# A change to a kernel

A Trainium2 kernel in raw Bass. Each change is traced through the code before it is run; then its result is given, and at the end why.

## The inputs

From the reference program:

~~~python
D_MODEL = 1024
BATCH = 1
SEQ = 1024
DEPTH = 2
CHUNK = 64
EPS = 1e-6
CONV_WIDTH = 3
CONV_DIM = D_MODEL // 2
RET_HEADS = 4
RET_HEAD_DIM = (D_MODEL // 2) // RET_HEADS
RET_DIM = RET_HEADS * RET_HEAD_DIM
ROPE_THETA = 10000.0
SB_HEADS = 8
SB_HEAD_DIM = D_MODEL // SB_HEADS
SB_DIM = SB_HEADS * SB_HEAD_DIM
SB_BLOCK = 128
FFN_MULT_OF = 256
D_FF = -(-8 * D_MODEL // (3 * FFN_MULT_OF)) * FFN_MULT_OF
EVEN_IN = 3 * CONV_DIM + 4 * RET_DIM
N_EVEN = (DEPTH + 1) // 2
N_ODD = DEPTH // 2
kernel_name = 'hybrid_conv_retention_stickbreaking_adaln_trunk'
_drawn_inputs = setup_inputs
def setup_inputs(seed: int = 0) -> dict:
    key = jax.random.key(seed)
    ks = jax.random.split(key, 17)
    def nrm(k, shape, fan_in, mult=1.0):
        return jax.random.normal(k, shape, jnp.float32) * (mult * fan_in ** -0.5)
    def gain(k, shape):
        return 1.0 + 0.02 * jax.random.normal(k, shape, jnp.float32)
    return {
        'x': jax.random.normal(ks[0], (BATCH, SEQ, D_MODEL), jnp.float32),
        'c': jax.random.normal(ks[1], (BATCH, D_MODEL), jnp.float32),
        'ada_w': nrm(ks[2], (DEPTH, D_MODEL, 6 * D_MODEL), D_MODEL, 0.5),
        'ada_b': 0.02 * jax.random.normal(ks[3], (DEPTH, 6 * D_MODEL), jnp.float32),
        'norm_mix_g': gain(ks[4], (DEPTH, D_MODEL)),
        'norm_ffn_g': gain(ks[5], (DEPTH, D_MODEL)),
        'ev_w_in': nrm(ks[6], (N_EVEN, D_MODEL, EVEN_IN), D_MODEL),
        'ev_conv_w': nrm(ks[7], (N_EVEN, CONV_WIDTH, CONV_DIM), CONV_WIDTH),
        'ev_ret_norm_g': gain(ks[8], (N_EVEN, RET_DIM)),
        'ev_w_out': nrm(ks[9], (N_EVEN, CONV_DIM + RET_DIM, D_MODEL), CONV_DIM + RET_DIM),
        'od_w_qkv': nrm(ks[10], (N_ODD, D_MODEL, 3 * SB_DIM), D_MODEL),
        'od_q_norm_g': gain(ks[11], (N_ODD, SB_HEAD_DIM)),
        'od_k_norm_g': gain(ks[12], (N_ODD, SB_HEAD_DIM)),
        'od_w_out': nrm(ks[13], (N_ODD, SB_DIM, D_MODEL), SB_DIM),
        'ffn_w_gate': nrm(ks[14], (DEPTH, D_MODEL, D_FF), D_MODEL),
        'ffn_w_up': nrm(ks[15], (DEPTH, D_MODEL, D_FF), D_MODEL),
        'ffn_w_down': nrm(ks[16], (DEPTH, D_FF, D_MODEL), D_FF),
    }
def setup_inputs(seed=0):
    import zlib
    import numpy as np
    out = dict(_drawn_inputs(seed))
    spreads = {}
    factors = {'norm_mix_g': 4.834,
     'norm_ffn_g': 25.08,
     'ev_ret_norm_g': 64.0,
     'od_q_norm_g': 200.0,
     'od_k_norm_g': 200.0,
     'od_w_qkv': 4.283,
     'od_w_out': 4.28}
    for name, (base, spread) in spreads.items():
        noise = np.random.default_rng([zlib.crc32(name.encode()), seed]).standard_normal(out[name].shape)
        drawn = base * np.exp(spread * noise) if base else spread * noise
        out[name] = __import__('jax').numpy.asarray(drawn.astype(out[name].dtype))
    for name, factor in factors.items():
        out[name] = (out[name] * factor).astype(out[name].dtype)
    return out
~~~

## The kernel

This version passes the check below. Parts that the changes do not touch are left out, as marked.

~~~python
from contextlib import ExitStack
import concourse.bass as bass
from concourse import mybir
F32 = mybir.dt.float32
F32R = mybir.dt.float32r
ALU = mybir.AluOpType
ACT = mybir.ActivationFunctionType
P = 128
T = 1024
D = 1024
KT = D // P
H = 512
NH = T // H
# ... lines 14 to 19 left out
SB_HEADS = 8
# ... lines 21 to 26 left out
SLOTS = 8
RAW = 2
# ... lines 29 to 35 stand in the diff
ONE = 1
UNITS = RET_HEADS * NH
RT = 4
SB_TILES = [(h, j) for h in range(NH) for j in reversed(range(4 * h + 4))]
NT = len(SB_TILES)
# ... lines 41 to 48 left out
WRING = 8
# ... lines 50 to 73 left out
PIECES = [0, 2, 1, 1, 1, 1, 1, 1, 1, 1, 1, 1]
TAKEN = [2, 4, 6, 8, 10, NT]
# ... lines 76 to 81 stand in the diff
    ("conv", 2, dict(slab=6, step=12, misc=1, ada=4)),
    ("ret", 1, dict(slab=16, step=32, misc=len(RET_MISC), ada=32)),
# ... lines 84 to 89 left out
    ("heads", 3, dict(slab=6, step=12, misc=12)),
    ("head6", 1, dict(slab=3, step=6, misc=6)),
# ... lines 92 to 102 left out
        for name, iters, per in PHASES:
# ... lines 104 to 111 left out
    def at(self, kind, phase, i, k):
        static = self.base[phase].get(kind, 0) + k
        return static, static + i * self.per[phase].get(kind, 0)
def build(nc, a):
# ... lines 116 to 118 left out
    with ExitStack() as ctx:
        sem = lambda name: ctx.enter_context(nc.semaphore(name))
        base = (nc.sbuf_base + 63) // 64 * 64
        KB = 1024
        def at(name, off, shape, dt=F32):
            return nc.alloc_sbuf_tensor_at(name, [P] + shape, dt, offset=base + off)
        XO, HO, WO, RO, QO, CO = 0, 32 * KB, 96 * KB, 144 * KB, 152 * KB, 200 * KB
        xT = at("xT", XO, [KT, T])
        hT = [at("h_hi", HO, [NH, KT, H], F32R), at("h_lo", HO + 32 * KB, [NH, KT, H], F32R)]
# ... lines 128 to 204 left out
        s_e = [at(f"s_e{n}", (XO + 10 * KB, WO + 46 * KB)[n], [H]) for n in range(2)]
        s_s = at("s_s", XO + 12 * KB, [SRING, 2, H], F32R)
        s_w = at("s_w", XO + 24 * KB, [2, 2, H], F32R)
        s_raw = at("s_raw", WO + 32 * KB, [H])
        s_sq = at("s_sq", WO + 34 * KB, [H])
        s_r = at("s_r", WO + 36 * KB, [H])
# ... lines 211 to 217 stand in the diff
        x_junk = at("x_junk", QO, [D])
        x_col = [at(f"x_col{n}", QO + 22 * KB + 64 * n, [KT]) for n in range(4)]
# ... lines 220 to 222 left out
        psO = ctx.enter_context(nc.psum_tensor("psO", [P, H], F32))
        psM = ctx.enter_context(nc.psum_tensor("psM", [P, H], F32))
        zbank = [psZ[:, 0], psZ[:, 1], psG[:, 2]]
        s_run = psG[:, 3]
        x_root = [psO[:], psZ[:, 0]]
# ... lines 228 to 234 stand in the diff
        const_in = sem("const_in")
        x_nat_in = [sem(f"x_nat_in{n}") for n in range(NH)]
# ... lines 237 to 251 left out
        gemm_done = sem("gemm_done")
# ... lines 253 to 262 left out
        n_newt = sem("n_newt")
        n_ht = sem("n_ht")
        n_hi = sem("n_hi")
        h_ready = sem("h_ready")
# ... lines 267 to 275 stand in the diff
        ob_lo = sem("ob_lo")
        conv_stored = [sem(f"conv_stored{n}") for n in range(2)]
# ... lines 278 to 299 left out
        m_back = [sem(f"m_back{n}") for n in range(NH)]
        fx_out = sem("fx_out")
        fx_back = [sem(f"fx_back{h}") for h in range(NH)]
# ... lines 303 to 342 left out
        s_wst = sem("s_wst")
        s_pv = sem("s_pv")
        s_o_copied = sem("s_o_copied")
# ... lines 346 to 350 left out
        def G(phase, i, s):
            return C.at("step", phase, i, s)[1] + 1
# ... lines 353 to 367 left out
        def half(h):
            return slice(H * h, H * h + H)
# ... lines 370 to 391 left out
        OUT_SLOTS = {"out0": (0, 1, 2, 3, 6, 7, 4, 5), "out1": (2, 0, 1, 3, 4, 6, 7, 5)}
        def SLOT(phase, s):
            if phase in ("qkv0", "heads", "head6"):
# ... lines 395 to 398 left out
                return s % 4
            return OUT_SLOTS[phase][s] if phase in ("out0", "out1") else s
# ... lines 401 to 406 stand in the diff
                     "out0": {0: (22,), 1: (23, 24, 25, 26, 27), 2: (28,), 3: (29, 30, 31)}}
        LATER = [t for t, (h, j) in enumerate(SB_TILES) if j != 4 * h + 3]
        ADDED = [t for t, (h, j) in enumerate(SB_TILES) if j]
        def later(hd, t):
            return hd * len(LATER) + sum(u < t for u in LATER)
        def added(hd, t):
            return hd * len(ADDED) + sum(u < t for u in ADDED)
        def first(i):
            return isinstance(i, int) and i == 0
# ... lines 416 to 419 left out
        def out_freed(eng, l, slot):
            phase = f"out{l}"
            eng.wait_ge(gemm_done, G(phase, 0, 8 + OUT_SLOTS[phase].index(slot)))
# ... lines 423 to 442 left out
        def loop(eng, iters, body):
            if iters == 1:
                body(0)
            else:
                with eng.Fori(0, iters) as i:
                    body(i)
# ... lines 449 to 461 left out
        def _(sp):
            def ada(phase, i, k):
# ... lines 464 to 466 left out
                g, part = divmod(k, ADA_PIECES)
# ... lines 468 to 474 left out
            def first_ada(g):
                for q in range(2):
                    rows = w["ada_w"][0][4 * P * q:4 * P * q + 4 * P]
                    sp.dma_start(ada_first[g][:, 4 * q:4 * q + 4], cols(rows, g * 4 * P, 4 * P)).then_inc(ada_first_in[2 * g + q], 16)
# ... lines 479 to 481 left out
            def f_load(l, i, r):
# ... lines 483 to 485 left out
                else:
                    last_ = ("p4",) if r >= 2 else ("p3", "p6")
                    sp.wait_ge(fw_ready, f_prod(l, i - 1, max(f_at(i - 1, n) for n in last_) + r % 2) + 1)
                m = w["ffn_w_gate" if r % 2 == 0 else "ffn_w_up"][l]
                c = P * (2 * i + r // 2)
                sp.dma_start(f_raw[:, r].rearrange("p (k c) -> p k c", c=P), m[:, c:c + P].rearrange("(k p) c -> p k c", p=P)).then_inc(fr_in[r], 16)
            def f_spill(l, i, e):
                sp.wait_ge(fe_lo, 4 * f_turn(l, i) + e + 1)
# ... lines 494 to 496 left out
            def hid_load(l, pair):
                for n in range(2):
                    sp.wait_ge(fs_out[n], 32 * (f_turn(l, pair) + 1))
                if pair in HID_AFTER:
                    sp.wait_ge(gemm_done, G(f"ffb{l}", 0, 16 * HID_AFTER[pair] + 15))
                else:
                    sp.wait_ge(fp_done, f_prod(l, PAIRS - 1, (1, 9, 11, 3)[pair]) + 1)
                b = HID_OF[pair]
                for q in range(2):
                    sp.dma_start(hidb[b][q][:].bitcast(F32), f_dram[2 * pair:2 * pair + 2, q].rearrange("f p t -> p f t")).then_inc(fh_in[b], 16)
            def x_again(l, h):
                sp.wait_ge(fp_done, f_prod(l, PAIRS - 1, 5 if h else 7) + 1)
                sp.wait_ge(fx_out, 48 * (l + 1))
                sp.dma_start(x_old[:, 1 - h], x_dram.rearrange("k p t -> p k t")[:, :, half(h)]).then_inc(fx_back[h], 16)
            def slab_load(phase, i, s):
                static, n = C.at("slab", phase, i, s)
# ... lines 513 to 518 stand in the diff
                for i in range(PAIRS - 1):
                    if i:
                        f_spill(l, i - 1, 3)
# ... lines 522 to 531 left out
                sp.wait_ge(fw_ready, f_prod(l, i, 9) + 1)
# ... lines 533 to 535 left out
                sp.wait_ge(fe_t12, 2 * f_turn(l, i) + 2)
# ... lines 537 to 540 left out
            for phase, iters, P_ in STREAM:
                if phase in ("ffb0", "ffb1"):
                    gate_up(int(phase[-1]))
                    for s in range(2, P_):
                        for pair in HID_BEFORE.get(s, ()):
                            hid_load(int(phase[-1]), pair)
                        slab_load(phase, 0, s)
                    continue
# ... lines 549 to 554 stand in the diff
                            continue
                        if phase == "conv" and first(i) and s == 2:
                            first_ada(1)
                            first_ada(3)
                            ada("conv", 0, 0)
# ... lines 560 to 566 stand in the diff
                    loop(sp, iters, body)
            for t in range(KT):
                out_copied(sp, t)
                sp.dma_start(out[0, P * t:P * t + P, :], out_nat[t][:]).then_inc(out_done, 16)
            sp.wait_ge(out_done, 16 * KT)
        @block.gpsimd
        def _(pool):
            pool.sem_inc(slab_ready, RAW)
            def f_block(l, i, b):
                n, loc = f_prod(l, i, b), PRODUCTS * i + b
                slot, src = f_w[:, loc % WRING], f_source(i, b)
                parts = [slice(0, H // 2), slice(H // 2, H)]
                if loc < WRING:
                    source_wait(pool, l, i, b)
                    out_freed(pool, l, 2 + loc // 2)
                    for q in range(2):
                        nc.gpsimd.tensor_scalar(slot[:, 0, parts[q]], src[:, parts[q]], 1.0, 1.0, ALU.mult, ALU.mult).then_inc(fw_hi_pool, 1)
                else:
                    pool.wait_ge(fw_hi, (PRODUCTS * PAIRS - WRING) * l + loc - WRING + 1)
                for q in range(2):
                    if loc < WRING:
                        pool.wait_ge(fw_hi_pool, 2 * (WRING * l + loc) + q + 1)
                    lo = nc.gpsimd.tensor_tensor(slot[:, 1, parts[q]], src[:, parts[q]], slot[:, 0, parts[q]].bitcast(F32), ALU.subtract)
                    lo.then_inc(fw_ready if q else fw_part, 1)
            def t1_low(l, k):
                pool.wait_ge(ft_hi, 16 * l + 8 + k + 1)
                src, hi, lo = xT[:, k, half(0)], hT[0][:, 1, k], hT[1][:, 1, k]
                for q in range(2):
                    part = slice(q * H // 2, (q + 1) * H // 2)
                    got = nc.gpsimd.tensor_tensor(lo[:, part], src[:, part], hi[:, part].bitcast(F32), ALU.subtract)
                got.then_inc(ft_ready["t1"], 1)
            def gate_up(l):
                for i in range(PAIRS):
                    for b in range(PRODUCTS):
                        f_block(l, i, b)
# ... lines 602 to 607 stand in the diff
                def body(i):
                    for s in range(P_):
                        static, n = C.at("slab", phase, i, s)
                        slot, raw = slot_w(SLOT(phase, s)), w_raw[static % RAW]
                        pool.wait_ge(raw_in[static % RAW], (static // RAW + 1) * 16 + i * (P_ // RAW * 16))
                        pool.wait_ge(slab_used, n + 1 + SLOTS - WINDOW[phase][s])
                        if phase == "conv" and s == 2:
                            pool.wait_ge(ada_first_sum, KT)
                        if phase == "conv" and s == 4:
                            pool.wait_ge(ada_first_sum, KT * FIRST_ADA)
                        if phase == "out0" and s == 4:
                            pool.wait_ge(r_z, RT * UNITS)
                        if phase == "out0" and s == 5:
                            pool.wait_ge(r_pv, RT * UNITS)
                        if phase == "out0" and s == 7:
                            pool.wait_ge(r_olo, UNITS)
                            for h in range(NH):
                                pool.wait_ge(ret_stored[h], 32 * (RET_HEADS - 1))
                        if phase in ("ffb0", "ffb1") and s < 2:
                            pool.wait_ge(fw_ready, f_prod(int(phase[-1]), PAIRS, 0))
                        if phase in ("ffb0", "ffb1") and 2 <= s < 6:
                            pool.wait_ge(fp_done, f_prod(int(phase[-1]), PAIRS - 1, 2 * s + 3) + 1)
                        if phase == "out1" and s == 4:
                            pool.wait_ge(s_qk3, 12 * SB_HEADS)
# ... lines 632 to 640 stand in the diff
                            nc.gpsimd.tensor_scalar(slot[:, 0, part], raw[:, part], 1.0, 1.0, ALU.mult, ALU.mult).then_inc(hi_done, 1)
                        for q in range(QUARTERS):
                            part = slice(q * D // QUARTERS, (q + 1) * D // QUARTERS)
# ... lines 644 to 650 stand in the diff
            pe.sem_inc(slab_used, SLOTS)
            pe.sem_inc(s_pv, WPAR)
# ... lines 653 to 660 left out
            def misc(phase, i, k, mms):
                pe.wait_ge(misc_read, M(phase, i, k) - 1)
                for mm in mms:
                    got = mm()
                got.then_inc(misc_done, 1)
            def proj(phase, i, s, slab, h, src, sub=0, kts=KT, part=None, ready=None, only=None):
                b = bank(phase, s)
                static, n = C.at("slab", phase, i, slab)
                wt = slot_w(SLOT(phase, slab))
                wk = [wt[:, q].rearrange("p (k c) -> p k c", k=kts) for q in range(2)]
                ks = only if only else range(kts) if part is None else range(part * kts // 2, (part + 1) * kts // 2)
                if ks[0] == 0:
                    pe.wait_ge(bank_read[b], uses(phase, i, s))
                    pe.wait_ge(slab_ready, n + 1 + RAW)
                for k in ks:
                    if ready:
                        ready(k)
                    cs = slice(P * sub, P * sub + P)
                    mm = three(psG[:, b], [q[:, k, cs] for q in wk],
                               [q[:, h, k] for q in src], k == 0, k == kts - 1)
                if ks[-1] == kts - 1:
                    mm.then_inc(gemm_done, 1)
            def used(phase, i, s, now=False):
                if now:
                    pe.wait_ge(gemm_done, G(phase, i, s))
                    pe.sem_inc(slab_used, 1)
# ... lines 687 to 744 left out
            def conv(i):
# ... lines 746 to 792 left out
            def pv(u, t):
                n = RT * u + t
                pe.wait_ge(r_wst, ONE + 3 * n + 3)
# ... lines 796 to 800 left out
                three(psO[:, P * t:], [q[:, t, :] for q in r_v[u % 2]], [wt[:, q, P * t:] for q in range(2)],
                      t == 0 and u % 2 == 0, t == RT - 1, skip_group_check=True).then_inc(r_pv, 1)
            def ret_stat(u):
# ... lines 804 to 810 stand in the diff
                            pe.wait_ge(m_back[h], 32)
# ... lines 812 to 819 stand in the diff
                else:
                    out_piece("out0", 0, n // 2, n % 2)
# ... lines 822 to 857 left out
            def out_proj(phase, norm, begun=0):
                for h in range(NH):
                    for m in range(KT):
                        if h == 0 and m < begun:
                            continue
                        out_piece(phase, h, m)
                        if h == 1:
                            used(phase, 0, 8 + m, m == KT - 1)
                            if m == STAT:
                                norm_pe(norm, 0)
# ... lines 868 to 992 left out
            def qkv_piece(phase, i, off, n):
                e, part = divmod(n, 2)
                s, h, _ = qkv_step(phase, e)
                proj(phase, i, 2 * off + e, off + s, h, hT, part=part,
                     ready=h_wait("norm2", h) if phase == "qkv0" and s == 0 else None)
# ... lines 998 to 1024 left out
            def cum_tile(hd, t):
                h, j = SB_TILES[t]
                c0 = max(0, P * j - H * h)
                pe.wait_ge(s_sp, (hd * NT + t) * 2 + 2)
# ... lines 1029 to 1031 left out
            def run_tile(hd, t):
# ... lines 1033 to 1036 left out
                pe.wait_ge(s_er, ONE + later(hd, t + 1))
# ... lines 1038 to 1040 left out
            def pv_tile(par, hd, t, wait_v=None):
                h, j = SB_TILES[t]
                c0 = max(0, P * j - H * h)
                nt = hd * NT + t
                if t == 0:
# ... lines 1046 to 1051 stand in the diff
            def slot(hd, par, t, z_next, fill=lambda: None, misc_step=lambda: None, before=None):
                if t + 2 < NT:
                    z_tile(par, hd, t + 2)
                elif z_next:
                    z_tile(1 - par, hd + 1, t + 2 - NT)
                cum_tile(hd, t)
                fill()
                if t:
                    misc_step()
                run_tile(hd, t)
                if t:
                    pv_tile(par, hd, t - 1)
                elif before is not None:
                    pv_tile(1 - par, before, NT - 1)
                if not t:
                    misc_step()
# ... lines 1068 to 1088 left out
            for b in (2, 3):
                pe.wait_ge(bank_read[b], C.bank_base["heads"][b])
            slot(0, 0, 0, False)
            def heads(i):
                head("heads", i, 0, 0 + 2 * i, (1, 2), 0)
# ... lines 1094 to 1103 stand in the diff
                bank_wait(pe, "ffb1", 0, last_step)
            for t in range(4, KT):
                out_turn(t)
        @block.scalar
        def _(act):
# ... lines 1109 to 1117 left out
            nc.scalar.add_instruction(mybir.InstLoadActFuncSet(name=nc.get_next_instruction_name(), act_func_set_id=LN_EXP_SET))
            act.sem_inc(n_sqd, 2 * KT)
# ... lines 1120 to 1125 stand in the diff
                nc.scalar.add_instruction(mybir.InstLoadActFuncSet(name=nc.get_next_instruction_name(), act_func_set_id=n))
            def norm_hi(norm, h, k):
                l, which = divmod(int(norm[-1]), 2)
                e = KT * (2 * l + h) + k
                sh = mod[:, l * MOD + 3 * KT * which + k:l * MOD + 3 * KT * which + k + 1]
                if which:
                    act.wait_ge(fn_ht, 12 * l + k + 1)
                    fn(hT[0][:, h, k], xT[:, k, half(h)], ACT.Identity, bias=sh).then_inc(fn_hi, 1)
                    return
                act.wait_ge(n_ht, e + 1)
                fn(hT[0][:, h, k], n_t[k % 2][:], ACT.Identity, bias=sh).then_inc(n_hi, 1)
            def norm_squares(norm, h, x_wait, tiles_after=lambda m: ()):
                g = 2 * int(norm[-1]) + h
                for k in range(KT):
# ... lines 1140 to 1142 left out
                    fn(n_sq[k % 2][:], xT[:, k, half(h)], ACT.Square).then_inc(n_sqd, 1)
# ... lines 1144 to 1214 left out
            def conv(i):
# ... lines 1216 to 1232 left out
            def qk_high(u, m):
                act.wait_ge(rot, 3 * (2 * u + m) + 3)
                fn((r_q, r_k)[m][u % 2][0][:], r_t[:], ACT.Copy).then_inc(qk_hi, 1)
            def v_copy(u):
                act.wait_ge(gemm_done, G("ret", 0, 4 * u))
                fn(r_vsb[:], psG[:, bank("ret", 4 * u)], ACT.Copy).then_inc(bank_read[bank("ret", 4 * u)], 1)
            def v_high(u):
# ... lines 1240 to 1242 left out
                fn(r_v[u % 2][0][:], psM[:].rearrange("p (j c) -> p j c", c=P), ACT.Copy).then_inc(r_vhi, 1)
            def gate_silu(u):
                act.wait_ge(gemm_done, G("ret", 0, 4 * u + 3))
                fn(sg[u % 2][:], psG[:, bank("ret", 4 * u + 3)], ACT.Silu).then_inc(bank_read[bank("ret", 4 * u + 3)], 1)
            def out_high(u):
                i, h = divmod(u, NH)
                act.wait_ge(r_on, 2 * u + 2)
                if u < UNITS - 2:
                    if u:
                        act.wait_ge(ret_stored[1 - h], 32 * ((u + 1) // 2))
                    fn(r_oh[:], r_o32[:], ACT.Copy).then_inc(r_ohi, 1)
                    act.wait_ge(r_ohi, u + 1)
                    act.dma_start(m_dram[0][4 + i, :, half(h)], r_oh[:].bitcast(F32)).then_inc(ret_stored[h], 16)
                else:
                    fn(hT[0][:, h, KT - 1], r_o32[:], ACT.Copy).then_inc(r_ohi, 1)
            def out_low_store(u):
                i, h = divmod(u, NH)
                act.wait_ge(r_olo, u + 1)
                act.dma_start(m_dram[1][4 + i, :, half(h)], r_ol[:].bitcast(F32)).then_inc(ret_stored[h], 16)
            def m_reload(h):
                act.wait_ge(conv_stored[h], 32 * 4)
                act.wait_ge(ret_stored[h], 32 * (RET_HEADS - 1))
                for q in range(2):
                    act.dma_start(hT[q][:, h, 0:KT - 1].bitcast(F32), m_dram[q][0:KT - 1, :, half(h)].rearrange("k p t -> p k t")).then_inc(m_back[h], 16)
            def x_reload(m):
                act.dma_start(xT[:, m:m + 4], x_dram[m:m + 4].rearrange("k p t -> p k t")).then_inc(x_back, 16)
            def ret_phase(u):
                i, h = divmod(u, NH)
                qk_high(u, 1)
                if u:
                    out_high(u - 1)
                if u + 1 == UNITS:
                    act.wait_ge(qk_lo, 2 * UNITS)
                    x_reload(0)
# ... lines 1277 to 1281 left out
                if h == 0:
                    act.wait_ge(misc_read, RM("k", u))
                    fn(r_kn[0][:], r_u[:].rearrange("p (j c) -> p j c", c=P), ACT.Copy).then_inc(kn_hi, 1)
# ... lines 1285 to 1288 left out
                if h == 0:
                    act.wait_ge(misc_done, RM("s", u))
                    fn(r_s[0][:], psM[:, 0:P], ACT.Copy).then_inc(rs_hi, 1)
# ... lines 1292 to 1296 left out
                fn(r_osb[:], psO[:], ACT.Copy).then_inc(r_ocp, 1)
# ... lines 1298 to 1305 left out
                if h == 0:
                    act.wait_ge(qd_mul, i + 1)
                    fn(r_qd[0][:], r_u[:], ACT.Copy).then_inc(qd_hi, 1)
                elif i + 1 < RET_HEADS:
                    act.wait_ge(r_wst, ONE + 3 * RT * (u + 1))
# ... lines 1311 to 1313 left out
            for h in range(NH):
                act.wait_ge(conv_stored[h], 32 * 4)
            v_high(0)
            for u in range(UNITS):
                ret_phase(u)
# ... lines 1319 to 1339 stand in the diff
                    act.dma_start(x_dram.rearrange("k p t -> p k t")[:, ks, half(h)], xT[:, ks, half(h)]).then_inc(fx_out, 16)
                def scaled(k):
                    act.wait_ge(gain_ready, 3 + 2 * l)
                    fn(f_t2[:, k], xT[:, k, half(1)], ACT.Copy, scale=modA[:, 2 * l + 1, k:k + 1]).then_inc(ft_u, 1)
                def w_high(loc):
                    i, b = divmod(loc, PRODUCTS)
# ... lines 1346 to 1349 left out
                    fn(f_w[:, loc % WRING, 0], f_source(i, b), ACT.Copy).then_inc(fw_hi, 1)
                def first_copy(i, m):
# ... lines 1352 to 1355 left out
                    fn(f_p1[:, m], psG[:, m], ACT.Copy).then_inc(fe_p1, 1)
# ... lines 1357 to 1366 left out
                def hid_high(i, e):
# ... lines 1368 to 1374 left out
                    fn(f_stg[e % 2][0], f_hid[e % 2], ACT.Copy).then_inc(fe_hi, 1)
                def t_high(name, k):
# ... lines 1377 to 1381 left out
                    n, src, hi = {"t2": (k, f_t2[:, k], f_t["t2"][0][:, k]), "t3": (4 + k, xT[:, k, half(0)], f_t["t3"][0][:, k]),
# ... lines 1383 to 1453 left out
            def ada_load(k):
                static, n = C.at("ada", "ffb0", 0, k)
                act.wait_ge(ada_step, ADA_FREE + 2 * n - 2)
                group, part = divmod(k, ADA_PIECES)
# ... lines 1458 to 1472 left out
            def qkv_first(phase, i, off, e, head):
# ... lines 1474 to 1482 left out
                else:
                    act.wait_ge(misc_done, M(phase, i, s) - 1)
                    fn(s_vsb[:], psG[:, bank(phase, s)], ACT.Copy).then_inc(bank_read[bank(phase, s)], 1)
            def qkv_second(phase, i, off, e, par, head):
# ... lines 1487 to 1493 left out
                else:
                    fn(s_v[par][0][:, 4 * h:4 * h + 4, :], psM[:].rearrange("p (j c) -> p j c", c=P), ACT.Copy).then_inc(s_vhi, 1)
# ... lines 1496 to 1507 left out
            def weights(hd, t):
# ... lines 1509 to 1511 left out
                nt = hd * NT + t
# ... lines 1513 to 1517 left out
                act.wait_ge(s_cum, nt + 1)
                act.wait_ge(s_wst, 3 + nt * 2 - 2)
# ... lines 1520 to 1533 stand in the diff
                elif z_next:
                    soft(hd + 1, t + 2 - NT)
                before_second()
                second_step()
# ... lines 1538 to 1547 left out
            act.sem_inc(s_we, ZRING)
# ... lines 1549 to 1558 left out
            slot(0, 0, False)
            def heads(i):
                head("heads", i, 0, 0 + 2 * i, (1, 2), 0)
                head("heads", i, 3, 1 + 2 * i, (2, 2), 1)
            loop(act, 3, heads)
# ... lines 1564 to 1571 stand in the diff
                    e = 2 * t + k4
                    act.wait_ge(end_done, e + 1)
                    fn(out_nat[t][:, H * k4:H * k4 + H], end_banks[e % 4], ACT.Copy).then_inc(end_read[e % 4], 1)
        @block.vector
        def _(dve):
            V = nc.vector
            dve.sem_inc(ada_step, ADA_FREE)
            for q in (tap, r_wst):
                dve.sem_inc(q, ONE)
            dve.sem_inc(s_wst, 3)
            dve.sem_inc(s_wm, 2)
            dve.sem_inc(s_spb, 2)
            def split(o, i_, hi_sem, hi_n, lo_sem, add=None):
                V.tensor_copy(o[0], i_).then_inc(hi_sem, 1)
                dve.wait_ge(hi_sem, hi_n)
                V.tensor_tensor(o[1], i_, o[0].bitcast(F32), ALU.subtract).then_inc(lo_sem, 1)
# ... lines 1588 to 1599 left out
            def ada_cols(phase, i, mk, c):
                dve.wait_ge(misc_done, M(phase, i, mk))
                at_ = bass.ds(c, 4)
                V.tensor_tensor(mod[:, at_], psM[:, 0:4], vecA[:, at_], ALU.add).then_inc(misc_read, 1)
# ... lines 1604 to 1608 left out
            class Norm:
# ... lines 1610 to 1629 left out
                def low(self, h, k):
# ... lines 1631 to 1633 left out
                    hi, lo = hT[0][:, h, k], hT[1][:, h, k]
# ... lines 1635 to 1728 left out
                V.tensor_tensor(z, csb[h][:], psG[:, bank("conv", s)], ALU.mult).then_inc(bank_read[bank("conv", s)], 1)
# ... lines 1730 to 1754 left out
            def conv(i):
# ... lines 1756 to 1783 left out
                        V.tensor_tensor(ob[h][:], yb[h][:], psG[:, bank("conv", s)], ALU.mult).then_inc(bank_read[bank("conv", s)], 1)
# ... lines 1785 to 1808 left out
            def qk_low(u, m):
                r = 2 * u + m
                hi, lo = (r_q, r_k)[m][u % 2]
# ... lines 1812 to 1850 left out
            def out_low(u):
                i, h = divmod(u, NH)
                dve.wait_ge(r_ohi, u + 1)
                if u < UNITS - 2:
                    if u:
                        dve.wait_ge(ret_stored[1 - h], 32 * ((u + 1) // 2))
                    hi, lo = r_oh[:], r_ol[:]
                else:
                    hi, lo = hT[0][:, h, KT - 1], hT[1][:, h, KT - 1]
                V.tensor_tensor(lo, r_o32[:], hi.bitcast(F32), ALU.subtract).then_inc(r_olo, 1)
# ... lines 1861 to 1895 left out
            rotate(0, 0)
            v_low(0)
# ... lines 1898 to 1910 stand in the diff
                b = bank(phase, s)
                if s in (0, 4):
                    dve.wait_ge(x_back, 32 * l + (16 if s == 0 else 32))
                g1 = l * MOD + 2 * KT + m
                dve.wait_ge(gemm_done, G(phase, 0, s))
                V.scalar_tensor_tensor(xT[:, m, half(h)], psG[:, b], mod[:, g1:g1 + 1], xT[:, m, half(h)], ALU.mult, ALU.add).then_inc(bank_read[b], 1)
            def w_sum(l, i, n):
                (name, m), g = SUMS[n], f_turn(l, i)
# ... lines 1919 to 2003 left out
            def gate_up_dve(l):
# ... lines 2005 to 2025 left out
                def out_12(i, m):
                    dve.wait_ge(fp_done, f_prod(l, i, f_at(i, "p3") + m) + 1)
                    got = f_hid[0] if m else f_sil[2]
# ... lines 2029 to 2180 left out
            def wsplit(hd, t):
# ... lines 2182 to 2186 left out
                if t in LATER:
                    m = later(hd, t)
                    dve.wait_ge(s_er, ONE + m + 1)
# ... lines 2190 to 2192 left out
                dve.wait_ge(s_pv, nt + 1)
                split([s_w[:, t % 2, n, c0:] for n in range(2)], s_w32[:, t % 2, c0:], s_wst, 3 + nt * 2 + 1, s_wst)
            def slot(hd, t, z_next, step=lambda: None):
                wsplit(hd, t)
                if t + 2 < NT:
                    softplus(hd, t + 2)
                elif z_next:
                    softplus(hd + 1, t + 2 - NT)
                step()
# ... lines 2202 to 2214 left out
            slot(0, 0, False)
            def heads(i):
                head("heads", i, 0, 0 + 2 * i, (1, 2), 0)
                head("heads", i, 3, 1 + 2 * i, (2, 2), 1)
            loop(dve, 3, heads)
# ... lines 2220 to 2226 stand in the diff
            for t in range(4, KT):
                e = 2 * t + 1
# ... lines 2229 to 2265 left out
~~~

## The check

Each version is built for the chip and then run in the instruction-level simulator with its race detector on. The run must end, and the outputs must be finite and agree with the reference within bounds. A version can fail by a data race, a semaphore race, a deadlock, NaN or inf, wrong values, a read of memory that it has not written, or a refusal by the build. The simulator fills memory that was never written with NaN and refuses most reads of bytes that still belong to an earlier tile.

## Change 1, to the kernel above

~~~diff
--- before.py
+++ after.py
@@ -29,7 +29,6 @@
 RPAR = 3
 WPAR = 2
 QUARTERS = 4
-STG = 4
 ADA_FREE = 4
 ADA_COLS = 4 * P
 ADA_PIECES = 4
@@ -76,6 +75,8 @@
 DONE = {t: e for e, t in enumerate(TAKEN)}
 ZRING = 3
 SRING = 3
+OUT_FILL = {6: 3, 7: 3, 8: 3, 9: 3, 10: 2, 11: 2}
+BEGUN = 2
 PHASES = [
     ("start", 1, dict(step=8, misc=2)),
     ("norm0", 1, dict(misc=2)),
@@ -211,7 +212,7 @@
         s_t = at("s_t", WO + 38 * KB, [H])
         s_vsb = at("s_vsb", WO + 40 * KB, [H])
         s_osb = at("s_osb", WO + 42 * KB, [2, H])
-        o_stg = [at(f"o_stg{n}", QO + 2 * KB * n, [H]) for n in range(STG)]
+        s_osp = [[at(f"s_osp{h}{q}", WO + (24 + 4 * h + 2 * q) * KB, [H], F32R) for q in range(2)] for h in range(NH)]
         w_sp3 = at("w_split3", QO + 8 * KB, [2, 2, D], F32R)
         ada_first = [at(f"ada_first{n}", (WO + 16 * KB, HO + 48 * KB, HO + 32 * KB, WO + 32 * KB)[n], [KT, 4 * P]) for n in range(FIRST_ADA)]
         first_acc = [ada_acc, at("ada_acc1", QO + 20 * KB, [4, P])]
@@ -228,7 +229,7 @@
         x_bank = [psG[:, 3], psZ[:, 1]]
         f_dram = nc.dram_tensor("f_spill", [2 * PAIRS, 2, P, T], F32, kind="Internal").ap()
         x_dram = nc.dram_tensor("x_spill", [KT, P, T], F32, kind="Internal").ap()
-        o_dram = nc.dram_tensor("o_spill", [KT, P, T], F32, kind="Internal").ap()
+        o_dram = [nc.dram_tensor(f"o_spill{n}", [KT, P, T], F32, kind="Internal").ap() for n in range(2)]
         m_dram = [nc.dram_tensor(f"m_spill{n}", [KT, P, T], F32, kind="Internal").ap() for n in range(2)]
         sp_turn = sem("sp_turn")
         pool_turn = sem("pool_turn")
@@ -267,9 +268,11 @@
         x_out = sem("x_out")
         x_back = sem("x_back")
         o_stored = [sem(f"o_stored{n}") for n in range(2)]
-        o_back = [sem(f"o_back{n}") for n in range(STG)]
-        o_hi = sem("o_hi")
-        o_ready = sem("o_ready")
+        o_back = [sem(f"o_back{h}") for h in range(NH)]
+        o_split_hi = sem("o_split_hi")
+        o_split_part = sem("o_split_part")
+        o_split_lo = sem("o_split_lo")
+        o_last = sem("o_last")
         out_done = sem("out_done")
         tap = sem("tap")
         ob_hi = sem("ob_hi")
@@ -401,6 +404,12 @@
         def slab_ap(raw, phase, s):
             n = 2 if phase in ("ffb0", "ffb1") else KT
             return raw.rearrange("p (k c) -> p k c", k=n)
+        O_SLABS = [("heads", i, s) for i in range(3) for s in range(6)] + [("head6", 0, s) for s in range(3)] + [("out1", 0, s) for s in range(KT)]
+        O_BEFORE = {O_SLABS[3 + 3 * hd]: (hd - 1, 1) for hd in range(1, KT)}
+        O_SPLIT = {O_SLABS[3 + 3 * hd]: (hd, 0) for hd in range(KT - 1)}
+        O_AFTER = {O_SLABS[5 + 3 * hd]: (hd, 0) for hd in range(KT - 1)} | {O_SLABS[4 + 3 * hd]: (hd - 1, 1) for hd in range(1, KT)}
+        def o_event(table, phase, i, s):
+            return table.get((phase, i, s)) if isinstance(i, int) else None
         ADA_AFTER = {"conv": {0: (0,), 1: (1,), 3: (2,), 4: (3,)},
                      "ret": {1: (0, 1), 5: (2, 3), 6: (4,), 7: (5,), 8: (6,), 9: (7, 8, 9, 10, 11), 10: (12,), 11: (13,),
                              12: (14,), 13: (15, 16, 17, 18, 19), 14: (20,), 15: (21,)},
@@ -513,6 +522,15 @@
                 sp.wait_ge(slab_ready, n + 1)
                 sp.sem_inc(sp_turn, 1)
                 sp.dma_start(slab_ap(w_raw[static % RAW][:], phase, s), slab_src(phase, i, s)).then_inc(raw_in[static % RAW], 16)
+            def o_store(hd, h):
+                sp.wait_ge(o_split_lo, 2 + 2 * hd + h + 1)
+                for q in range(2):
+                    sp.dma_start(o_dram[q][hd, :, half(h)], s_osp[h][q][:].bitcast(F32)).then_inc(o_stored[h], 16)
+            def o_fetch(h):
+                sp.wait_ge(gemm_done, G("head6", 0, 5))
+                sp.wait_ge(o_stored[h], ONE + 32 * (KT - 1))
+                for q in range(2):
+                    sp.dma_start(hT[q][:, h, 0:KT - 1].bitcast(F32), o_dram[q][0:KT - 1, :, half(h)].rearrange("k p t -> p k t")).then_inc(o_back[h], 16)
             def gate_up(l):
                 for r in range(4):
                     f_load(l, 0, r)
@@ -549,6 +567,11 @@
                 def body(i):
                     for s in range(P_):
                         slab_load(phase, i, s)
+                        stored = o_event(O_AFTER, phase, i, s)
+                        if stored:
+                            o_store(*stored)
+                        if phase == "out1" and s in (2, 4):
+                            o_fetch((s - 2) // 2)
                         if phase == "conv" and first(i) and s < 2:
                             if s == 1:
                                 load_x(1)
@@ -560,7 +583,7 @@
                             ada("conv", 0, 1)
                         for k in ADA_AFTER.get(phase, {}).get(s, ()):
                             ada("ret" if phase == "out0" else phase, i, k)
-                if phase == "conv":
+                if phase in ("conv", "heads"):
                     for i in range(iters):
                         body(i)
                 else:
@@ -602,6 +625,19 @@
                         if (i, b) == (1, 1):
                             for k in range(4):
                                 t1_low(l, k)
+            def o_split(hd, h):
+                n = 2 * hd + h
+                pool.wait_ge(s_o_copied, ONE + n + 1)
+                if hd:
+                    pool.wait_ge(o_stored[h], ONE + 32 * hd)
+                hi, lo = s_osp[h]
+                parts = [slice(0, H // 2), slice(H // 2, H)]
+                for part in parts:
+                    nc.gpsimd.tensor_scalar(hi[:, part], s_osb[:, h, part], 1.0, 1.0, ALU.mult, ALU.mult).then_inc(o_split_hi, 1)
+                for q, part in enumerate(parts):
+                    pool.wait_ge(o_split_hi, 2 * n + q + 1)
+                    got = nc.gpsimd.tensor_tensor(lo[:, part], s_osb[:, h, part], hi[:, part].bitcast(F32), ALU.subtract)
+                    got.then_inc(o_split_lo if q else o_split_part, 1)
             for phase, iters, P_ in STREAM:
                 if phase in ("ffb0", "ffb1"):
                     gate_up(int(phase[-1]))
@@ -632,9 +668,13 @@
                         if phase == "out1" and s == 5:
                             pool.wait_ge(s_pv, WPAR + NT * (SB_HEADS - 1))
                         if phase == "out1" and s == 7:
+                            pool.wait_ge(s_wst, 3 + 2 * NT * SB_HEADS)
+                        earlier = o_event(O_BEFORE, phase, i, s)
+                        if earlier:
+                            o_split(*earlier)
+                        if phase == "out1" and s == 3:
                             for h in range(NH):
-                                pool.wait_ge(o_stored[h], ONE + 16 * KT)
-                            pool.wait_ge(s_wst, 3 + 2 * NT * SB_HEADS)
+                                pool.wait_ge(o_stored[h], ONE + 32 * (KT - 1))
                         pool.sem_inc(pool_turn, 1)
                         for q in range(QUARTERS):
                             part = slice(q * D // QUARTERS, (q + 1) * D // QUARTERS)
@@ -644,7 +684,14 @@
                             pool.wait_ge(hi_done, QUARTERS * n + (q + 1))
                             lo = nc.gpsimd.tensor_tensor(slot[:, 1, part], raw[:, part], slot[:, 0, part].bitcast(F32), ALU.subtract)
                             lo.then_inc(slab_ready if q == QUARTERS - 1 else lo_part, 1)
-                loop(pool, iters, body)
+                        later_ = o_event(O_SPLIT, phase, i, s)
+                        if later_:
+                            o_split(*later_)
+                if phase == "heads":
+                    for i in range(iters):
+                        body(i)
+                else:
+                    loop(pool, iters, body)
         last = lambda phase: C.base[phase]["step"]
         @block.tensor
         def _(pe):
@@ -804,7 +851,7 @@
                 pe.wait_ge(r_ocp, 2 * u + 2)
                 misc("ret", 0, RET_MISC.index(("stat", u)), [lambda: nc.tensor.matmul(
                     psM[:], ones_head, r_osq[:], start=True, stop=True)])
-            def out_piece(phase, h, m, part=None):
+            def out_piece(phase, h, m, part=None, only=None):
                 def ready(k):
                     if phase == "out0":
                         if k == 0:
@@ -812,8 +859,11 @@
                         if k == KT - 1:
                             pe.wait_ge(r_olo, UNITS - 1 + h)
                     else:
-                        pe.wait_ge(o_ready, 8 * h + k + 1)
-                proj(phase, 0, 8 * h + m, m, h, hT, part=part, ready=ready if m == 0 else None)
+                        if k == 0:
+                            pe.wait_ge(o_back[h], 32)
+                        if k == KT - 1:
+                            pe.wait_ge(o_last, h + 1)
+                proj(phase, 0, 8 * h + m, m, h, hT, part=part, ready=ready if m == 0 else None, only=only)
             def ret_fill(u, n):
                 if u + 1 < UNITS:
                     ret_piece(u + 1, n // 2, n % 2)
@@ -1046,6 +1096,8 @@
                     pe.wait_ge(misc_read, hd * 6 + (C.base["qkv0"]["misc"] + 6))
                 if j == 4 * h + 3:
                     pe.wait_ge(s_o_copied, ONE + hd * 2 + h)
+                    if isinstance(hd, int) and hd == SB_HEADS - 1 and h:
+                        pe.wait_ge(o_last, 1)
                 pe.wait_ge(s_wst, 3 + nt * 2 + 2)
                 three(psO[:, c0:], [s_v[par][n][:, j, :] for n in range(2)],
                       [s_w[:, t % 2, n, c0:] for n in range(2)], j == 4 * h + 3, j == 0, skip_group_check=True).then_inc(s_pv, 1)
@@ -1094,10 +1146,15 @@
                 head("heads", i, 3, 1 + 2 * i, (2, 2), 1)
             loop(pe, 3, heads)
             head("head6", 0, 0, 6, (7, 0), 0)
+            def out_fill(t):
+                done = sum(n for at_, n in OUT_FILL.items() if at_ < t)
+                for n in range(done, done + OUT_FILL.get(t, 0)):
+                    m, k = divmod(n, KT)
+                    out_piece("out1", 0, m, only=(k,))
             for t in range(1, NT):
-                slot(7, 1, t, False)
+                slot(7, 1, t, False, lambda: out_fill(t))
             pv_tile(1, 7, NT - 1)
-            out_proj("out1", "norm3")
+            out_proj("out1", "norm3", BEGUN)
             gate_up(1)
             down("ffb1")
             for last_step in range(108, 112):
@@ -1120,6 +1177,7 @@
             act.sem_inc(n_rs, 2 * NH)
             for q in (s_o_copied, o_stored[0], o_stored[1], s_er):
                 act.sem_inc(q, ONE)
+            act.sem_inc(o_split_lo, 2)
             def fn(o, i_, f, **kw):
                 return nc.scalar.activation(o, i_, f, **kw)
             def load_set(n):
@@ -1319,21 +1377,6 @@
             out_high(UNITS - 1)
             act.wait_ge(r_olo, UNITS)
             x_reload(4)
-            def reload(stg, x_free):
-                for n in range(16):
-                    h, k = divmod(n, KT)
-                    if n == 0:
-                        for hh in range(NH):
-                            act.wait_ge(o_stored[hh], ONE + 16 * KT)
-                    if n >= STG:
-                        act.wait_ge(o_ready, n - STG + 1)
-                    act.dma_start(stg[n % STG][:], o_dram[k, :, half(h)]).then_inc(o_back[n % STG], 16)
-                    if n == 3:
-                        x_free()
-                    if n in (4, 11):
-                        if n == 11:
-                            act.wait_ge(x_back, 48)
-                        x_reload(0 if n == 4 else 4)
             def gate_up(l, x_wait):
                 norm = f"norm{2 * l + 1}"
                 def x_spill(h, ks):
@@ -1520,14 +1563,15 @@
                 fn(s_w32[:, t % 2, c0:], zbank[t % ZRING][:, c0:], ACT.Exp).then_inc(s_we, 1)
             def copy_out(hd, hd_static, h):
                 act.wait_ge(s_pv, hd * NT + (WPAR + (4 if h == 0 else NT)))
-                act.wait_ge(o_stored[h], ONE + hd * 16)
+                act.wait_ge(o_split_lo, hd * 2 + (h + 1))
                 fn(s_osb[:, h], psO[:], ACT.Copy).then_inc(s_o_copied, 1)
-                act.wait_ge(s_o_copied, ONE + hd * 2 + (h + 1))
-                act.dma_start(o_dram[bass.ds(hd, 1), :, half(h)].rearrange("o p t -> p (o t)"), s_osb[:, h]).then_inc(o_stored[h], 16)
+            def copy_last(h):
+                act.wait_ge(s_pv, 7 * NT + (WPAR + (4 if h == 0 else NT)))
+                fn(hT[0][:, h, KT - 1], psO[:], ACT.Copy).then_inc(s_o_copied, 1)
             def slot(hd, t, z_next, first_step=lambda: None, second_step=lambda: None, before_second=lambda: None):
                 weights(hd, t)
                 if t == 5:
-                    copy_out(hd, None, 0)
+                    (copy_last(0) if isinstance(hd, int) and hd == SB_HEADS - 1 else copy_out(hd, None, 0))
                 first_step()
                 if t + 2 < NT:
                     soft(hd, t + 2)
@@ -1564,8 +1608,10 @@
             head("head6", 0, 0, 6, (7, 0), 0)
             for t in range(1, NT):
                 slot(7, t, False)
-            copy_out(7, None, 1)
-            reload(o_stg, lambda: act.wait_ge(s_wst, 3 + 2 * NT * SB_HEADS))
+            act.wait_ge(s_wst, 3 + 2 * NT * SB_HEADS)
+            x_reload(0)
+            copy_last(1)
+            x_reload(4)
             gate_up(1, x_wait("out1", lambda h, k: (0, 8 * h + k)))
             for t in range(KT):
                 for k4 in range(2 if t < 4 else 1):
@@ -1898,13 +1944,9 @@
             qk_low(0, 0)
             for u in range(UNITS - 1):
                 ret_phase(u)
-            def unload(stg, h_last):
-                for n in range(16):
-                    h, k = divmod(n, KT)
-                    if n == 0:
-                        dve.wait_ge(gemm_done, h_last)
-                    dve.wait_ge(o_back[n % STG], 16 * (n // STG + 1))
-                    split([q[:, h, k] for q in hT], stg[n % STG][:], o_hi, n + 1, o_ready)
+            def last_low(h):
+                dve.wait_ge(s_o_copied, ONE + 2 * SB_HEADS - 1 + h)
+                V.tensor_tensor(hT[1][:, h, KT - 1], psO[:], hT[0][:, h, KT - 1].bitcast(F32), ALU.subtract).then_inc(o_last, 1)
             def out_step(phase, s):
                 l = int(phase[-1])
                 h, m = divmod(s, KT)
@@ -2220,7 +2262,9 @@
             head("head6", 0, 0, 6, (7, 0), 0)
             for t in range(1, NT):
                 slot(7, t, False)
-            unload(o_stg, last("out1"))
+                if t == 5:
+                    last_low(0)
+            last_low(1)
             out_dve("out1", Norm("norm3"))
             gate_up_dve(1)
             down_dve("ffb1")
~~~

### Trace

1. The diff, in order.
- Constants: `STG` goes; `OUT_FILL` and `BEGUN = 2` come.
- SBUF: `o_stg` (QO) is replaced by four 2 KiB buffers `s_osp`, WO+24 to WO+32 KiB.
- DRAM: `o_dram` becomes a hi/lo pair.
- Semaphores: `o_back` per half, `o_split_hi`, `o_split_part`, `o_split_lo`, `o_last`.
- Tables `O_BEFORE`, `O_SPLIT`, `O_AFTER`.
- SP: `o_store`, `o_fetch`, "heads" unrolled.
- Pool: `o_split`, "heads" unrolled, `o_stored` wait moved from out1 s=7 to s=3.
- PE: `only=`, new ready waits, an `o_last` wait in `pv_tile`, `out_fill`.
- ACT: `reload` removed, `copy_out` without a DMA, `copy_last`, two bare `x_reload` calls.
- DVE: `unload` replaced by `last_low`.

2. Table order. `O_SLABS` has 18 heads slabs (0..17), head6 18..20, out1 21..28. Pool: after slab 3 comes split (0,0); around slab 6, (0,1) then (1,0); around slab 21, (5,1) then (6,0); before slab 24 (out1 s=3), (6,1). So n = 2hd+h runs 0..13 in order, and the waits `2 * n + q + 1` on `o_split_hi` match. Both loops are static, so `i` is an int and each key is found.

3. Is `s_osb` reused too early? `copy_out(hd,h)` waits `o_split_lo` >= 2hd+h+1. The count starts at 2, and split (hd-1,h) brings it to 2+2(hd-1)+h+1 = 2hd+h+1. Head 0 passes on the initial 2. Closed by `act.sem_inc(o_split_lo, 2)`.

4. Is `s_osp` reused too early? `o_store` waits for 2+2hd+h+1, exactly its own split. The next split of that half waits `ONE + 32 * hd`, the full count of both stores of every earlier head, before more are issued. No wait on `o_stored[h]` takes a partial sum of later stores. Closed.

5. Can SP and Pool block each other? Pool at out1 s=3 waits for 225 on both `o_stored`. Store (6,1) follows SP's load of out1 slab 4, which needs `slab_ready >= n+1` with a start of RAW = 2, so slab 2 ready. Pool finished slab 2 before that wait, and split (6,1) also comes before it. Store (6,0) follows the load of slab 2, which needs slab 0; split (6,0) follows slab 0. A middle trip, hd=2: split (3,0) after slab 12 needs store (2,0), issued after SP's load of slab 11. No cycle.

6. Fetch into `hT`. `o_fetch` waits `G("head6",0,5)`, the last of six head6 steps reading `hT`, then 225 on `o_stored[h]`. It writes tiles 0..6; tile 7 comes from `copy_last` and `last_low`. `out_piece` waits `o_back[h]` 32 at k=0 and `o_last` h+1 at k=7. Every tile has its producer before the read.

7. Fill trips on PE. t=6 does n=0..2, t=7 3..5, t=8 6..8, t=9 9..11, t=10 12,13, t=11 14,15: sixteen matmul groups, m=0 and m=1 complete. n=7 (t=8) needs `o_last` 1, given after DVE slot 5. `out_proj(..., BEGUN)` skips exactly m=0,1 of half 0. Slabs 0 and 1 depend on no head 7 work after t=6. The bank map is among the left-out lines, so the banks of steps 0 and 1 cannot be named.

8. `psO` between halves. `pv_tile(7,4)` has h=1, j=7 and waits `s_o_copied` ONE+15 and `o_last` 1. ACT `copy_last(0)` needs `s_pv` 84+2+4, tiles 0..3, done by PE slot 4. DVE `wsplit(7,5)` waits nt+1 = 90 on `s_pv`, the same tiles. Neither needs tile 4, so there is no cycle. `last_low(0)` waits ONE+15 and `last_low(1)` ONE+16, so ACT and DVE do not read the bank together. DVE takes one PSUM input and writes SBUF: legal. Closed.

9. `s_osp` against weight slots. A slot of [2, D] fp32 is 8 KiB, so WO+24..32 would be one slot. The heads line of `SLOT` and `slot_w` are left out; the new Pool wait stands before out1 s=3, slot 3, which fits that slot. What heads puts there is not printed; no fault can be claimed.

10. `x_reload(0)` writes XO..XO+16 KiB, over `s_e0` and part of `s_s`. ACT first waits `s_wst` 3+192, all splits. The last weight needs `s_cum` of tile 11, issued behind `run_tile(7,10)` on PE, so printed reads of `s_s` are over. `x_reload(4)` writes XO+16..32, over `s_w`; `copy_last(1)` has waited `s_pv` 84+2+12, all PVs. Memory ordering closes for the printed buffers; the holders of XO..XO+10 are left out.

11. The waits that left with `reload`. The old code had `if n == 11: act.wait_ge(x_back, 48)` before the second reload. Now the sequence is `x_reload(0)`, `copy_last(1)`, `x_reload(4)`. Does anything else require the first DMA to be complete? `copy_last(1)` waits only `s_pv`, from PE. PE's last PV needs `s_wst`, and its fills need `o_back` and `o_last`; none needs `x_back`. The DVE wait for `x_back` 48 comes in `out_step` s=0, after `last_low(1)`, and ACT does not wait for it before issuing the second reload.

12. Numbers on `x_back`. Layer 0 leaves 32. The first reload adds 16 to reach 48, the second 16 to reach 64. DVE waits 48 to read `xT` tiles 0..3 and 64 for tiles 4..7. Only the last PV and a 512-column copy lie between the two issues, while each reload moves 128 x 16 KiB = 2 MiB. Both are therefore in flight together. The Trainium skill's DMA page says completion is not FIFO per issuing engine, and that two DMAs in flight on one semaphore can pass a wait by early completions of the second. So 48 can be met by increments of either reload, and DVE may read `xT[:, 0]` before its data is in.

13. Does layer 0 excuse it? There `x_reload(0)` is in the last `ret_phase` and `x_reload(4)` follows `r_olo`; lines 1277-1281 and 1298-1305 are left out and may hold an `x_back` wait. The layer 1 sequence is printed whole and has none, so step 12 stands.

14. Weighing. The split/store/fetch chain, the fills and `psO` close by count. The fault that remains is the wait on `x_back` 48, which increments of two unordered DMAs can meet. It depends on timing for its effect on the data, but the missing order exists on every schedule. Hidden bank and slot maps, and whether the detector orders two DMAs of one queue, leave real doubt. The forecast is a semaphore race on `x_back`.

Verdict before the run: it fails with a semaphore race (chance of passing: 40 in 100).

### Result

The version failed with a semaphore race.

~~~text
SemaphoreRace: DVE (I-23261) waits for semaphore $148 x_back >= 48, which can be met by Activation (I-18422) (incremented it to 48) and also by Activation (I-18425) (incremented it to 64): on hardware the wait may pass after either.
~~~

## Trying a fix

Step 12 found this: I-18422 is `x_reload(0)`, taking `x_back` from 32 to 48, and I-18425 is `x_reload(4)`, taking it to 64. One cure is to issue the second only after the first's full count; ACT can supply that order by restoring the removed wait.

~~~diff
--- before.py
+++ after.py
@@ -1612,4 +1612,5 @@
             x_reload(0)
             copy_last(1)
+            act.wait_ge(x_back, 48)
             x_reload(4)
             gate_up(1, x_wait("out1", lambda h, k: (0, 8 * h + k)))
~~~

The second reload's increments now come after all those that 48 counts, so neither the DVE wait nor the new one can be met by them. No deadlock arises: `copy_last(1)` is already issued and the first DMA needs no further work from ACT. The 64 total is unchanged. The remaining risk is a hidden fault: left-out holders of XO, the bank maps of the fills, or the order between `x_dram` stores and the now earlier reload. Chance of passing: 77 in 100.

The patched version passed the check.

The run confirms that the restored wait removes the reported race; it was not run on a chip. The patch cures the fault: the second reload is issued only once the first has landed. It gives up only the overlap of those two reloads; the splits, fetches and fills of the change stay. Asking for 64 already at `s == 0` in `out_step` is another place to mend, not run.

## Why change 1 failed

The Trainium skill's DMA page gives the rule: the engines of one DMA finish separately, so two DMAs in flight on one semaphore can make up a count together. The passing kernel had `act.wait_ge(x_back, 48)` at `n == 11`, between its two reloads. A chip could be harmed: DVE could update `xT` tiles 0 to 3 before they land, and a late write could overwrite the update.

The trace in hindsight. The forecast was right. Steps 11 and 12 decided it. Step 12's "Only the last PV" is too narrow: by the printed waits, `s_wst` 195 vouches for the PVs of head 7 only up to tile 9, so the PVs of tiles 10 and 11 and the fills n=14 and 15 may still be open between the two issues. The two reloads can be in flight together, but nothing shows that they always are; the race needs only the missing order. Step 10's claim that reads of `s_s` are over rests partly on left-out lines, since the body of `run_tile` is not fully printed. Steps 7 and 9 leave the bank and slot maps open, and step 13 leaves layer 0 open. The result confirms the missing order that step 14 left in doubt. That the patched version passes with one wait added answers, for the simulator, the doubts about banks, slots and the holders of XO to XO+10.

To carry over. When a change deletes a block that issued DMAs, list the waits inside it; if two DMAs it leaves behind increment one semaphore and a wait counts only the first, check that the second's increments come after that wait or after the first's full count, or that each DMA has its own semaphore. A wait for the sum of both, such as the one for 32 on `o_back[h]`, needs neither.
